# A change to a kernel

A Trainium2 kernel in Tile. Each change is traced through the code before it is run; then its result is given, and at the end why.

## The inputs

From the reference program:

~~~python
D_MODEL = 1024
BATCH = 1
SEQ = 2048
DEPTH = 1
DEC_BATCH = 8
DEC_SEQ = 1
PAST_LEN = 16384
PAGE_SIZE = 128
D_MIX = D_MODEL
POOL_WIDTH = D_MIX // 4
POOL_WINDOWS = (2, 4, 8, 16)
POOL_GROUPS = len(POOL_WINDOWS)
POOL_GROUP_DIM = POOL_WIDTH // POOL_GROUPS
POOL_BUF = max(POOL_WINDOWS) - 1
DN_WIDTH = D_MIX // 2
DN_HEAD_DIM = 128
DN_HEADS = DN_WIDTH // DN_HEAD_DIM
DN_CONV = 4
DN_CHUNK = 64
CONF_WIDTH = D_MIX - POOL_WIDTH - DN_WIDTH
CONF_HEADS = 4
CONF_HEAD_DIM = CONF_WIDTH // CONF_HEADS
CONF_WIDTH_K = 31
D_FF = 4 * D_MODEL
EPS = 1e-6
OFF_POOL = 0
OFF_QKV = OFF_POOL + POOL_WIDTH
OFF_Z = OFF_QKV + 3 * DN_WIDTH
OFF_B = OFF_Z + DN_WIDTH
OFF_A = OFF_B + DN_HEADS
OFF_GLU = OFF_A + DN_HEADS
N_IN = OFF_GLU + 2 * CONF_WIDTH
kernel_name = 'hybrid_pool_gdn_conformer_decoder_step'
_first_inputs = setup_inputs
_narrow_inputs = setup_inputs
~~~

The reference program's inputs, by name, type and shape:

~~~text
x_prompt: float32 [1, 2048, 1024]
x_sample: float32 [8, 1, 1024]
state_pool: float32 [1, 8, 15, 256]
state_qkv_conv: float32 [1, 8, 3, 1536]
state_delta: float32 [1, 8, 4, 128, 128]
state_conv: float32 [1, 8, 30, 256]
c_prompt: float32 [1, 1024]
c_sample: float32 [8, 1024]
w_ada: float32 [1, 1024, 6144]
b_ada: float32 [1, 6144]
g_norm1: float32 [1, 1024]
g_norm2: float32 [1, 1024]
w_in: float32 [1, 1024, 2824]
pool_w: float32 [1, 4, 64, 64]
pool_scale: float32 [1, 256]
qkv_conv_w: float32 [1, 4, 1536]
a_log: float32 [1, 4]
dt_bias: float32 [1, 4]
dn_norm_g: float32 [1, 128]
conf_dw_w: float32 [1, 31, 256]
conf_dw_b: float32 [1, 256]
conf_ln_g: float32 [1, 256]
conf_ln_b: float32 [1, 256]
conf_pw_w: float32 [1, 256, 256]
w_out: float32 [1, 1024, 1024]
w_ff1: float32 [1, 1024, 4096]
w_ff2: float32 [1, 4096, 1024]
g_final: float32 [1024]
~~~

## The kernel

This version passes the check below. Parts that the changes do not touch are left out, as marked.

~~~python
import math
from contextlib import ExitStack
import concourse.bass as bass
import concourse.tile as tile
from concourse import mybir
from concourse.masks import make_identity
from concourse._compat import with_exitstack
F32 = mybir.dt.float32
F32R = mybir.dt.float32r
BF16 = mybir.dt.bfloat16
I32 = mybir.dt.int32
AF = mybir.ActivationFunctionType
ALU = mybir.AluOpType
AX = mybir.AxisListType
P = 128
D = 1024
T = 2048
NS = 8
KT = D // P
NG = 4
GT = T // NG
# ... lines 22 to 24 left out
H = 4
# ... lines 26 to 28 left out
HP = 3000
HX = 2
AP = 50
TCARGS = dict(schedule_with_timeline_sim=True)
WB = 2
OP_PLAN = [(0, range(8)), (1, range(16)), (0, range(8, 16))]
EARLY = (0,)
EP = 10000
XP = 20000
MP = 10000
# ... lines 39 to 44 stand in the diff
    shape = list(ap.shape)
    shape.insert(axis, n)
    return ap.unsqueeze(axis).to_broadcast(shape)
@with_exitstack
def hybrid_trunk(
    ctx: ExitStack,
    tc: tile.TileContext,
    x_prompt, x_sample, state_pool, state_qkv_conv, state_delta, state_conv, c_prompt, c_sample,
    w_ada, b_ada, g_norm1, g_norm2, w_in, pool_w, pool_scale, qkv_conv_w, a_log, dt_bias,
    dn_norm_g, conf_dw_w, conf_dw_b, conf_ln_g, conf_ln_b, conf_pw_w, w_out, w_ff1, w_ff2, g_final,
    y_prompt, y_sample, np_prompt, np_sample, nq_prompt, nq_sample, nd_prompt, nd_sample,
    nc_prompt, nc_sample,
):
    nc = tc.nc
    PSUM = bass.MemoryType.PSUM
    xp = x_prompt[0]
    xs = x_sample.rearrange("b t d -> (b t) d")
    w_ada, w_in, w_out, w_ff1, w_ff2 = w_ada[0], w_in[0], w_out[0], w_ff1[0], w_ff2[0]
    cst = ctx.enter_context(tc.tile_pool(name="cst", bufs=1))
    wp = ctx.enter_context(tc.tile_pool(name="wp", bufs=2))
    xpool = ctx.enter_context(tc.tile_pool(name="xpool", bufs=4))
    dram = ctx.enter_context(tc.tile_pool(name="scr", bufs=1, space=bass.MemoryType.DRAM))
    g1_scr = dram.tile([KT, 9, P], F32, name="g1_scr")
    g2_scr = dram.tile([KT, 9, P], F32, name="g2_scr")
    y_scr = dram.tile([D, T], F32, name="y_scr")
    z_scr = dram.tile([512, T], F32, name="z_scr")
    x1_scr = dram.tile([T + NS, D], F32, name="x1_scr")
    g_scr = dram.tile([NG, 16, P], F32, name="g_scr")
    a_scr = dram.tile([NG, 8, 16, 16, 16], F32, name="a_scr")
    i_scr = dram.tile([NG, 8, 16, 16, 16], F32, name="i_scr")
    u_scr = dram.tile([32, P], F32, name="u_scr")
    ident = cst.tile([P, P], F32, name="ident")
    make_identity(nc, ident)
# ... lines 78 to 86 left out
    for e in range(2):
        nc.vector.reduce_sum(out=half[:, e:e + 1], in_=ident.rearrange("p (a e r) -> p e a r", e=2, r=16)[:, e], axis=AX.XY)
# ... lines 89 to 96 left out
    def rsqrt(v, n, w, tag):
# ... lines 98 to 101 left out
        for _ in range(3):
# ... lines 103 to 106 left out
    wcount, lo_share, wnum = [1], [LS], [0]
    def split_lo(lo, full, hi):
        wcount[0] += 1
        eng = nc.gpsimd if wcount[0] % lo_share[0] == 1 else nc.vector
        eng.tensor_tensor(out=lo, in0=full, in1=hi, op=ALU.subtract)
    wq = [nc.scalar]
    def load_raw(src):
        raw = wp.tile([P, KT, P], F32, tag="raw", name="raw")
        wnum[0] += 1
        (nc.sync if 2 < wnum[0] <= FIRST_SYNC else wq[0]).dma_start(out=raw, in_=src.rearrange("(k p) m -> p k m", p=P))
        return raw
    def load_unit(src, early=None):
        raw = load_raw(src)
        if early is None:
            hi = wp.tile([P, KT, P], F32R, tag="whi", name="whi", bufs=WB)
            lo = wp.tile([P, KT, P], F32R, tag="wlo", name="wlo", bufs=WB)
        else:
            hi = early.tile([P, KT, P], F32R, tag="kT", name="whi")
            lo = early.tile([P, KT, P], F32R, tag="BT", name="wlo")
        with tc.high_priority(offset=HP):
            nc.scalar.copy(out=hi, in_=raw)
            split_lo(lo, raw, hi)
        return hi, lo
    def unit_mm(ps, w, act, c0, n, pending=()):
        hi, lo = w
        i = 0
        for k in range(KT):
            for _ in pending:
                break
            ah, al = act[0][k][:, c0:c0 + n], act[1][k][:, c0:c0 + n]
            for a, b in ((hi, ah), (hi, al), (lo, ah)):
                nc.tensor.matmul(out=ps, lhsT=a[:, k, :], rhs=b, start=(i == 0), stop=(i == 3 * KT - 1))
                i += 1
    def norm_stats(xt, n, v):
        junk = junk_tile()
        nc.scalar.activation(out=junk[:n, 0:xt.shape[-1]], in_=xt[:n], func=AF.Square, accum_out=v)
    def row_rstd(v, n, w, tag):
        nc.vector.tensor_scalar(out=v, in0=v, scalar1=1.0 / D, scalar2=EPS, op0=ALU.mult, op1=ALU.add)
        return rsqrt(v, n, w, tag)
    def load_rows(src, n, xt=None):
        if xt is None:
            xt = xpool.tile([P, D], F32, tag="x", name="xt")
        nc.sync.dma_start(out=xt[:n], in_=src)
        return xt
    def rows_to_act(*args):
        for _ in rows_to_act_steps(0, *args):
            pass
    def rows_to_act_steps(prio, rows, act, col, part, trp, tmp):
        n = len(rows) * P
        for k in range(KT):
            with tc.high_priority(offset=prio):
# ... lines 158 to 160 left out
                full = tmp()[:, 0:n]
                pv = ps.rearrange("p a b -> p (a b)")[:, 0:n]
                A, sh = modT[:, 8 * part + 8 + k, 8:9], modT[:, 8 * part + k, 8:9]
                hi = act[0][k][:, col:col + n]
# ... lines 165 to 171 left out
    def sample_act(xt, part, trp):
        ps = trp()
        for k in range(KT):
            nc.tensor.transpose(ps[:, k, :], xt[:NS, k * P:(k + 1) * P], ident[:NS, :NS])
        full = sm.tile([P, KT, NS], F32, tag="fulls", name="fulls", bufs=1)
        nc.vector.tensor_tensor(out=full, in0=ps, in1=modT[:, 8 * part + 8:8 * part + 16, 0:8], op=ALU.mult)
        nc.vector.tensor_tensor(out=full, in0=full, in1=modT[:, 8 * part:8 * part + 8, 0:8], op=ALU.add)
        return full
    def put_samples(full, act, col):
        for k in range(KT):
            hi = act[0][k][:, col:col + NS]
            nc.scalar.copy(out=hi, in_=full[:, k, :])
            nc.vector.tensor_tensor(out=act[1][k][:, col:col + NS], in0=full[:, k, :], in1=hi, op=ALU.subtract)
    modT = cst.tile([P, 48, 9], F32, name="modT")
    ssq2 = cst.tile([P, 17, 2], F32, name="ssq2")
    nc.vector.memset(ssq2, 1.0)
    rs2 = cst.tile([P, 17], F32, name="rs2")
    with ExitStack() as ph1:
        p1 = ph1.enter_context(tc.tile_pool(name="p1", bufs=1))
        sm = ph1.enter_context(tc.tile_pool(name="sm", bufs=2))
        hp = ph1.enter_context(tc.tile_pool(name="hp", bufs=2 * KT + 2 * HX))
        cv = ph1.enter_context(tc.tile_pool(name="cv", bufs=2))
        din = ph1.enter_context(tc.tile_pool(name="din", bufs=6))
        d4 = ph1.enter_context(tc.tile_pool(name="d4", bufs=2))
        iv = ph1.enter_context(tc.tile_pool(name="iv", bufs=1))
        sc = ph1.enter_context(tc.tile_pool(name="sc", bufs=2))
        pmm = ph1.enter_context(tc.tile_pool(name="pmm", bufs=3, space=PSUM))
        ptr = ph1.enter_context(tc.tile_pool(name="ptr", bufs=2, space=PSUM))
        pdl = ph1.enter_context(tc.tile_pool(name="pdl", bufs=3, space=PSUM))
# ... lines 201 to 211 left out
        c9 = cv.tile([P, 527], F32, tag="th", name="c9")[0:72, 0:P]
        nc.sync.dma_start(out=c9[0:64], in_=c_sample.rearrange("b (k p) -> (b k) p", p=P))
        nc.sync.dma_start(out=c9[64:72], in_=c_prompt.rearrange("b (k p) -> (b k) p", p=P))
        cth = cv.tile([P, 527], F32, tag="acc", name="cth")[0:72, 0:P]
# ... lines 216 to 219 left out
        ps = tr_tile("ps_c")
        nc.tensor.transpose(ps[:, 0, 0:72], c9, ident[:72, :72])
        nc.scalar.activation(out=cT[:, :, 0:9], in_=ps[:, 0, 0:72].rearrange("p (b k) -> p k b", k=KT), func=AF.Copy, scale=0.5)
        brow = cv.tile([P, 527], F32, tag="s2", name="brow")
# ... lines 224 to 227 left out
        ps = tr_tile("ps_bT")
# ... lines 229 to 249 left out
            row = cv.tile([P, 527], F32, tag="raw", name="mrow")[:, 0:512]
# ... lines 251 to 254 left out
            msum = sm.tile([P, 4, 9], F32, tag="msum", name="msum")
# ... lines 256 to 325 left out
            th = cv.tile([P, 527], F32, tag="th", name="th")
# ... lines 327 to 342 left out
            raw = cv.tile([P, 527], F32, tag="raw", name="craw")
            acc = cv.tile([P, 527], F32, tag="acc", name="cacc")
# ... lines 345 to 357 left out
            s2 = cv.tile([P, 527], F32, tag="s2", name="s2")[:, 0:GT]
# ... lines 359 to 380 left out
            zg = cv.tile([P, 527], F32, tag="acc", name="zg")
            th = cv.tile([P, 527], F32, tag="th", name="zth")
# ... lines 383 to 411 left out
                junk = cv.tile([P, 527], F32, tag="s2", name="ljunk")
# ... lines 413 to 433 left out
                xx = cv.tile([P, 527], F32, tag="acc" if n > NS else "raw", name="swx")
                nc.vector.tensor_scalar(out=xx[:, 0:n], in0=pv, scalar1=lng[:, t, :], scalar2=lnb[:, t, :],
                                        op0=ALU.mult, op1=ALU.add)
                th = cv.tile([P, 527], F32, tag="th" if n > NS else "raw", name="swth")
# ... lines 438 to 449 left out
            th = cv.tile([P, 527], F32, tag="th", name="gth")
# ... lines 451 to 476 left out
                yt = cv.tile([P, 527], F32, tag="s2", name="yc")[:, 0:GT]
# ... lines 478 to 486 left out
            u = cv.tile([P, 527], F32, tag="raw", name="pu")
# ... lines 488 to 493 left out
            t1 = cv.tile([P, 527], F32, tag="acc", name="pt1")
            s = cv.tile([P, 527], F32, tag="s2", name="psm")
# ... lines 496 to 519 left out
            yt = cv.tile([P, 527], F32, tag="acc", name="ya")[:, 0:GT]
# ... lines 521 to 547 left out
            ba = cv.tile([P, 527], F32, tag="raw", name="ba")[0:16, 0:GT + NS]
# ... lines 549 to 576 left out
        def delta_prep(g, st):
            V, A = nc.vector, nc.scalar
            for hf in range(2):
# ... lines 580 to 587 left out
                QK = d4.tile([P, 8, P], F32, tag="QK", name="QK")
# ... lines 589 to 642 left out
                X = d4.tile([P, 8, P], F32, tag="X", name="X")
# ... lines 644 to 758 left out
            def finish(hf, osq):
                col0 = g * GT + hf * 256
                f = sm.tile([P, 8], F32, tag="of", name="of")
                V.tensor_scalar(out=f, in0=st['qsq'][hf], scalar1=4 * EPS, scalar2=EPS * DK, op0=ALU.add, op1=ALU.mult)
                V.scalar_tensor_tensor(out=f, in0=osq, scalar=1.0 / DK, in1=f, op0=ALU.mult, op1=ALU.add)
                fr = rsqrt(f, P, 8, "fr")
                o = st['q'][hf].rearrange("p h (c t) -> p c h t", c=2)
                zt = d4.tile([P, H, 256], F32, tag="X", name="zt")
                nc.sync.dma_start(out=zt, in_=z_scr[:, col0:col0 + 256].rearrange("(h p) t -> p h t", p=P))
                for c in range(2):
                    Q.tensor_tensor(out=o[:, c], in0=o[:, c], in1=bc(fr[:, 4 * c:4 * c + 4], 2, P), op=ALU.mult)
                    ps = dl_tile([P, 4, P], "ps_oT")
                    for h in range(H):
                        nc.tensor.transpose(ps[:, h, :], o[:, c, h, :], ident)
                    V.tensor_tensor(out=zt[:, :, c * P:(c + 1) * P], in0=ps, in1=zt[:, :, c * P:(c + 1) * P], op=ALU.mult)
                nc.sync.dma_start(out=y_scr[256:768, col0:col0 + 256].rearrange("(h p) t -> p h t", p=P), in_=zt)
# ... lines 775 to 797 left out
                t = cv.tile([P, 527], F32, tag="s2", name="rows")[:, 0:512].rearrange("p (a b) -> p a b", a=4)
# ... lines 799 to 809 left out
            hist = cv.tile([P, 527], F32, tag="raw", name="phist")
# ... lines 811 to 830 left out
                t_ = cv.tile([P, 527], F32, tag="raw", name="chist")
# ... lines 832 to 857 left out
                rowsC = cv.tile([P, 527], F32, tag="raw", name="rowsC")
# ... lines 859 to 916 left out
            o = sm.tile([P, 32], F32, tag="so", name="so", bufs=1)
# ... lines 918 to 957 left out
            ct = cv.tile([P, 527], F32, tag="raw", name="ct")[:, 0:256]
# ... lines 959 to 962 left out
                gs = cv.tile([P, 527], F32, tag="raw", name="gs1")[0:NS, 0:512]
                xr = cv.tile([P, 527], F32, tag="acc", name="xr")[0:NS, 0:512]
# ... lines 965 to 999 left out
                    gt = cv.tile([P, 527], F32, tag="th", name="g1")
# ... lines 1001 to 1005 left out
            gd = cv.tile([P, 527], F32, tag="acc", name="gated")[:, 0:512]
# ... lines 1007 to 1039 left out
                gr = cv.tile([P, 527], F32, tag="s2", name="gr")[0:72, 0:P]
                nc.scalar.copy(out=gr, in_=ps[0:72, i, :])
                nc.sync.dma_start(out=scr.rearrange("k j p -> (k j) p"), in_=gr)
        act, steps = load_act(0)
# ... lines 1044 to 1056 left out
        steps = ()
        cw = p1.tile([P, 12, 4], F32, name="cw")
        for q in range(3):
            rowsA = cv.tile([P, 527], F32, tag="th", name="rowsA")
# ... lines 1061 to 1065 left out
        rowsB = cv.tile([P, 527], F32, tag="s2", name="rowsB")[:, 0:2 * P]
# ... lines 1067 to 1072 left out
        ps = tr_tile("ps_chc")
# ... lines 1074 to 1109 left out
        wba_raw = sm.tile([P, KT, 8], F32, tag="wbar", name="wba_raw", bufs=1)
        nc.sync.dma_start(out=wba_raw, in_=w_in[:, BA0:BA0 + 8].rearrange("(k p) m -> p k m", p=P))
        wba = p1.tile([P, KT, 16], F32R, name="wba")
        nc.scalar.copy(out=wba[:, :, 0:8], in_=wba_raw)
        nc.vector.tensor_tensor(out=wba[:, :, 8:16], in0=wba_raw, in1=wba[:, :, 0:8], op=ALU.subtract)
        jobs = []
        for g in range(NG):
            st = {'dec': [], 'inv': []}
            jobs.append((None, g, st, None))
            def glu_jobs():
                for t in range(2):
                    jobs.append((w_in[:, GLG0 + t * P:GLG0 + (t + 1) * P], g, st, lambda g, st, pss, t=t: gate_unit(g, pss, t)))
                    jobs.append((w_in[:, GLA0 + t * P:GLA0 + (t + 1) * P], g, st, lambda g, st, pss, t=t: glu_unit(g, pss, t)))
            def pool_jobs():
                for t in range(2):
                    jobs.append((w_in[:, t * P:(t + 1) * P], g, st, lambda g, st, pss, t=t: pool_unit(g, pss, t)))
            def z_jobs(hs):
                for h in hs:
                    jobs.append((w_in[:, Z0 + h * P:Z0 + (h + 1) * P], g, st, lambda g, st, pss, h=h: z_unit(g, pss, h)))
            def kv_jobs():
                jobs.append((None, g, st, "gates"))
                for part, nm in ((1, 'kt'), (2, 'vt')):
                    jobs.append((None, g, st, nm))
                    for h in range(H):
                        c0 = QKV0 + (4 * part + h) * P
                        jobs.append((w_in[:, c0:c0 + P], g, st,
                                     lambda g, st, pss, h=h, part=part, nm=nm: kv_unit(g, pss, part, h, st[nm])))
            def q_jobs():
                jobs.append((None, g, st, 'q'))
                for h in range(H):
                    c0 = QKV0 + h * P
                    jobs.append((w_in[:, c0:c0 + P], g, st, lambda g, st, pss, h=h: q_unit(g, pss, h, st['q'], st['qsq'])))
# ... lines 1142 to 1149 left out
        for q, tiles in OP_PLAN:
            jobs.append((None, q, {}, "load_w"))
            for tt in tiles:
# ... lines 1153 to 1155 left out
                if tt >= 12 and first_last is None:
                    first_last = sum(j[0] is not None for j in jobs)
                jobs.append((y_scr[:, tt * P:(tt + 1) * P], 0, {},
                             lambda g, st, pss, tt=tt, q=q, done=done: op_unit(pss[0], tt, q, done)))
        w_jobs = [j[0] for j in jobs if j[0] is not None]
        wi = len(w_ready)
        scan = inv = smp = None
        for src, g, st, what in jobs:
            if src is not None:
                if wi == first_last:
                    finish_all(scan)
                if wi < len(w_jobs):
                    w_ready.append(load_unit(w_jobs[wi]))
                    wi += 1
                w = w_ready.pop(0)
                if wi >= len(w_jobs) - len(op_tiles) or wi == len(w_jobs):
                    while op_tiles and len(xres) < 2:
                        load_xres(*op_tiles.pop(0))
                start(what(g, st, [first_pss.pop(0)] if first_pss else project(g, act, w, steps)))
                tick()
            elif what is None:
# ... lines 1177 to 1179 left out
                else:
                    act, steps = load_act(g)
                st['qsq'] = [sm.tile([P, 8], F32, tag=f"qsq{hf}", name=f"qsq{g}_{hf}") for hf in range(2)]
            elif what == "gates":
# ... lines 1184 to 1188 left out
            elif what in ('kt', 'vt', 'q'):
                shape = [P, H, 256] if what == 'q' else [P, 2, H, P]
                st[what] = [din.tile(shape, F32, tag="din", name=f"{what}{g}_{hf}") for hf in range(2)]
# ... lines 1192 to 1199 left out
            elif what == "delta":
# ... lines 1201 to 1205 left out
                    rows_out([halo_q[:, i, :] for i in range(12)], 3, 1.0, nq_prompt[0, 0])
                    rows_out([halo_g[:, t, :] for t in range(2)], 30, 0.5, nc_prompt[0, 0])
            elif what == "load_w":
                if smp is None:
                    smp = samples()
                    start(smp)
                steps = ()
                with tc.high_priority(offset=AP):
                    act = load_w(g)
# ... lines 1215 to 1429 stand in the diff
        'g_final']
_OUTS = [(1, 2048, 1024), (8, 1, 1024), (1, 1, 15, 256), (1, 8, 15, 256), (1, 1, 3, 1536), (1, 8, 3, 1536),
         (1, 1, 4, 128, 128), (1, 8, 4, 128, 128), (1, 1, 30, 256), (1, 8, 30, 256)]
def kernel(**inputs):
# ... lines 1434 to 1440 stand in the diff
        arrays[f"in_{name}"] = a
        args.append(nc.dram_tensor(f"in_{name}", a.shape, mybir.dt.from_np(a.dtype), kind="ExternalInput").ap())
    for i, shape in enumerate(_OUTS):
        args.append(nc.dram_tensor(f"out_{i}", shape, F32, kind="ExternalOutput").ap())
    with tile.TileContext(nc, **TCARGS) as tc:
        hybrid_trunk(tc, *args)
    r = run_bass_kernel_spmd(nc, [arrays], core_ids=[0])
    return tuple(r.results[0][f"out_{i}"] for i in range(len(_OUTS)))
~~~

## The check

Each version is built for the chip and then run in the instruction-level simulator with its race detector on. The run must end, and the outputs must be finite and agree with the reference within bounds. A version can fail by a data race, a semaphore race, a deadlock, NaN or inf, wrong values, a read of memory that it has not written, or a refusal by the build. The simulator fills memory that was never written with NaN and refuses most reads of bytes that still belong to an earlier tile. Tile gives a tile its slot at its first write; tiles of one tag take their slots in the order in which the code first writes them, while other ready work may be reordered; a deadlock over slots is found when the kernel is built. The race detector takes semaphore waits and drains, with what follows from them, as order. Queue order serves between TensorE's matmuls and transposes, except in the row-tile case below; on another engine it does not order a compute instruction's write after an earlier compute instruction's read, whatever the distance. It also counts as data races, when nothing orders them, two engines on one PSUM bank and 32-partition quadrant, reads included; two matmuls from different row tiles of one tiling mode into one bank and quadrant; and two Pool instructions in which different Q7 cores both read or both write the same 16 partitions, the cores being counted from each operand's start partition. A wait on an engine's compute instruction covers its earlier compute instructions. Most reads of SBUF or PSUM bytes last written under another tensor's name are refused, padding included.

## Change 1, to the kernel above

~~~diff
--- before.py
+++ after.py
@@ -39,6 +39,10 @@
 FIRST_SYNC = 4
 FIRST_MODS = {0: (1,), 1: (3,)}
 LS = 3
+XB = 12
+AO = 4
+WE = 4
+TB = 8
 ORDER = ["gp01kq23"] * 4
 RSQRT_MAGIC = 1597463007.0
 def bc(ap, axis, n):
@@ -1215,215 +1219,372 @@
         while bg:
             tick()
     wq[0] = nc.sync
-    lo_share[0] = 100000
-    FG = [(0, 8), (8, 8)]
     NF = DFF // P
+    NP = NF // 2
+    A11, A12, A22, S1, S2, S3, S4 = range(7)
+    B11, B21, B22, T1, T2, T3, T4 = range(7)
+    P1, P6, P5, P2, P7, P3, P4 = (A11, B11), (S2, T2), (S1, T1), (A12, B21), (S3, T3), (S4, B22), (A22, T4)
+    PRODUCTS = ((P1, "x", True, False), (P6, "y", True, True), (P5, "v", True, False), (P2, "x", False, True),
+                (P7, "z", True, False), (P3, "v", False, True), (P4, "z", False, True))
+    LEFT_ORDER = [p[0][0] for p in PRODUCTS]
+    RIGHT_ORDER = [p[0][1] for p in PRODUCTS]
+    PAIRS = ((0, 0), (0, 1), (1, 0))
     with ExitStack() as ph2:
+        ao = ph2.enter_context(tc.tile_pool(name="ao", bufs=AO))
+        xa = ph2.enter_context(tc.tile_pool(name="xa", bufs=28 - XB))
+        we = ph2.enter_context(tc.tile_pool(name="we", bufs=WE))
+        wt = ph2.enter_context(tc.tile_pool(name="wt", bufs=4))
+        tp = ph2.enter_context(tc.tile_pool(name="tp", bufs=TB))
         f1 = ph2.enter_context(tc.tile_pool(name="f1", bufs=1))
-        sm = ph2.enter_context(tc.tile_pool(name="sm2", bufs=9))
-        w2p = ph2.enter_context(tc.tile_pool(name="w2p", bufs=2))
-        acp = ph2.enter_context(tc.tile_pool(name="acp", bufs=1))
-        ap = ph2.enter_context(tc.tile_pool(name="ap", bufs=3))
-        at = ph2.enter_context(tc.tile_pool(name="at", bufs=2))
-        hp = ph2.enter_context(tc.tile_pool(name="hp2", bufs=2 * KT))
-        pf2 = ph2.enter_context(tc.tile_pool(name="pf2", bufs=5, space=PSUM))
-        pf1 = ph2.enter_context(tc.tile_pool(name="pf1", bufs=3, space=PSUM))
-        g2 = f1.tile([P, D], F32, name="g2")
-        gf = f1.tile([P, D], F32, name="gf")
-        a32 = f1.tile([P, 2, 32], F32, name="a32")
-        nc.gpsimd.memset(a32, 0.0)
+        sm = ph2.enter_context(tc.tile_pool(name="sm2", bufs=2))
+        ph3 = ph2.enter_context(ExitStack())
+        xb = ph3.enter_context(tc.tile_pool(name="xb", bufs=XB))
+        psa = ph2.enter_context(tc.tile_pool(name="psa", bufs=3, space=PSUM))
+        psb = ph2.enter_context(tc.tile_pool(name="psb", bufs=5, space=PSUM))
+        V, A, Q = nc.vector, nc.scalar, nc.gpsimd
+        def bank(name, pool=None):
+            return (pool or psb).tile([P, 512], F32, tag="b" if pool is psa else "a", name=name)
+        def tmp(name):
+            return tp.tile([P, 512], F32, tag="t", name=name)
+        def add(eng, out, in0, in1):
+            eng.tensor_tensor(out=out, in0=in0, in1=in1, op=ALU.add)
+        def sub(eng, out, in0, in1):
+            eng.tensor_tensor(out=out, in0=in0, in1=in1, op=ALU.subtract)
+        def split(entry, full):
+            A.copy(out=entry[:, 0, :], in_=full)
+            sub(V, entry[:, 1, :], full, entry[:, 0, :])
+        def wtmp(name):
+            return wt.tile([P, 512], F32, tag="w", name=name)
+        def left_sums(a11, a12, a21, a22, tmp):
+            s1, s2, s3, s4 = (tmp(f"s{i}") for i in range(1, 5))
+            add(Q, s1, a21, a22)
+            sub(Q, s2, s1, a11)
+            sub(Q, s3, a11, a21)
+            sub(Q, s4, a12, s2)
+            return {A11: a11, A12: a12, A22: a22, S1: s1, S2: s2, S3: s3, S4: s4}
+        def right_ops(b11, b12, b21, b22, place):
+            out = {}
+            def put(o, full):
+                out[o] = place(o)
+                split(out[o], full)
+            put(B11, b11)
+            sub(Q, b11, b12, b11)
+            put(B22, b22)
+            sub(Q, b12, b22, b12)
+            sub(Q, b22, b22, b11)
+            put(T2, b22)
+            put(B21, b21)
+            put(T1, b11)
+            put(T3, b12)
+            sub(Q, b21, b21, b22)
+            put(T4, b21)
+            return out
+        a_scr = [[dram.tile([P, 4, 7, 256], F32, name=f"a_scr{g}_{p}") for p in range(NP)] for g in range(2)]
+        a_s = f1.tile([P, NF, NS], F32, name="a_s")
+        a32 = f1.tile([P, 2, 2, 32], F32, name="a32")
+        Q.memset(a32, 0.0)
         chunks = f1.tile([P, 256], F32, name="chunks")
+        xsT = f1.tile([P, KT, 32], F32, name="xsT")
+        Q.memset(xsT, 0.0)
+        def x_entry(i, name):
+            pool = xb if i < XB else xa
+            return pool.tile([P, 2, 512], F32R, tag="x", name=name)
+        def x_rows_of(gi, th, pool, tag):
+            rows = []
+            for i in range(4):
+                xt = pool.tile([P, D], F32, tag=tag, name="xt2")
+                t = 8 * gi + 4 * th + i
+                load_rows(x1_scr[t * P:(t + 1) * P, :], P, xt)
+                A.activation(out=xt, in_=xt, func=AF.Copy, scale=rs2[:, t:t + 1])
+                rows.append(xt)
+            return rows
+        def x_full(rows, k, th, f, ps):
+            Ak, sh = modT[:, 32 + k, 8:9], modT[:, 24 + k, 8:9]
+            for i in range(4):
+                nc.tensor.transpose(ps[:, i * P:(i + 1) * P], rows[i][:, k * P:(k + 1) * P], ident)
+            if th:
+                A.activation(out=f, in_=ps, func=AF.Identity, scale=Ak, bias=sh)
+            else:
+                V.tensor_scalar(out=f, in0=ps, scalar1=Ak, scalar2=sh, op0=ALU.mult, op1=ALU.add)
+        def x_ops(j, full):
+            order = []
+            def place(o):
+                order.append(o)
+                return x_entry(7 * j + len(order) - 1, "xo")
+            return right_ops(full[0, 0], full[0, 1], full[1, 0], full[1, 1], place)
+        def x_ops_first(rows, j):
+            full = {}
+            for kk in range(2):
+                for th in range(2):
+                    full[kk, th] = tmp("full")
+                    x_full(rows[th], j + 4 * kk, th, full[kk, th], bank("ps_h"))
+            return x_ops(j, full)
+        f_scr = [dram.tile([P, 2, 512], F32, name=f"f_scr{k}") for k in range(KT)]
+        def x_later(th):
+            rows = x_rows_of(1, th, xpool, "x")
+            for k in range(KT):
+                f = tmp("full")
+                x_full(rows, k, th, f, bank("ps_h", psa))
+                nc.sync.dma_start(out=f_scr[k][:, th, :], in_=f)
+        def x_ops_second(j):
+            full = {}
+            for kk in range(2):
+                ft = xpool.tile([P, 2, 512], F32, tag="x", name="ft")
+                nc.sync.dma_start(out=ft, in_=f_scr[j + 4 * kk])
+                full[kk, 0], full[kk, 1] = ft[:, 0, :], ft[:, 1, :]
+            return x_ops(j, full)
+        ring = [0]
+        def entry(slots):
+            pool, tag = slots[ring[0] % len(slots)]
+            ring[0] += 1
+            return pool.tile([P, 2, 512], F32R, tag=tag, name="wo")
+        RING1 = [(wp, "whi"), (wp, "wlo"), (we, "e"), (we, "e"), (wp, "whi"), (wp, "wlo")] + [(we, "e")] * (WE - 2)
+        def w1_load(p):
+            return [load_raw(w_ff1[:, (2 * p + i) * P:(2 * p + i + 1) * P]) for i in range(2)]
+        def w1_ops(raws):
+            with tc.high_priority(offset=HP):
+                r1, r2 = (r.rearrange("p k m -> p (k m)") for r in raws)
+                ops = left_sums(r1[:, 0:512], r1[:, 512:1024], r2[:, 0:512], r2[:, 512:1024], wtmp)
+                out = {}
+                for o in LEFT_ORDER:
+                    out[o] = entry(RING1)
+                    split(out[o], ops[o])
+            return out
+        def terms(ps, w, x, j, start, stop):
+            c = slice(j * P, j * P + P)
+            for i, (a, b) in enumerate(PAIRS):
+                nc.tensor.matmul(out=ps, lhsT=w[:, a, c], rhs=x[:, b, :], start=start and i == 0, stop=stop and i == 2,
+                                 skip_group_check=True)
+        def unit(w, x):
+            b = {n: bank("ps_" + n) for n in "xyvz"}
+            got = {}
+            for n, ((l, r), name, first, last) in enumerate(PRODUCTS):
+                for j in range(4):
+                    terms(b[name], w[l], x[j][r], j, first and j == 0, last and j == 3)
+                if n == 0:
+                    s = tmp("s")
+                    A.copy(out=s, in_=b["x"])
+                elif n == 1:
+                    u2 = tmp("u2")
+                    add(V, u2, b["y"], s)
+                elif n == 2:
+                    t5 = tmp("t5")
+                    add(V, t5, b["v"], u2)
+                elif n == 3:
+                    got[0] = tmp("c11")
+                    A.activation(out=got[0], in_=b["x"], func=AF.Relu)
+                elif n == 4:
+                    add(V, t5, b["z"], t5)
+                    got[3] = t5
+                elif n == 5:
+                    got[1] = tmp("c12")
+                    add(V, got[1], b["v"], u2)
+                else:
+                    add(V, u2, b["z"], u2)
+                    got[2] = u2
+            return got
+        def unit_by_k(w, x_of):
+            b = [bank(f"ps_{n}", psb if n < 5 else psa) for n in range(7)]
+            for j in range(4):
+                x = x_of(j)
+                for n, ((l, r), *_) in enumerate(PRODUCTS):
+                    terms(b[n], w[l], x[r], j, j == 0, j == 3)
+            s, u2, t5 = tmp("s"), tmp("u2"), tmp("t5")
+            A.copy(out=s, in_=b[0])
+            add(V, u2, b[1], s)
+            add(V, t5, b[2], u2)
+            add(V, s, b[3], s)
+            A.activation(out=s, in_=s, func=AF.Relu)
+            c12 = tmp("c12")
+            add(V, c12, b[5], t5)
+            add(V, t5, b[4], t5)
+            add(V, u2, b[4], u2)
+            add(V, u2, b[6], u2)
+            return {0: s, 1: c12, 2: u2, 3: t5}
+        def a_ops(gi, p, c):
+            Q.tensor_tensor(out=c[0], in0=c[0], in1=c[0], op=ALU.mult)
+            for i in (2, 1, 3):
+                V.scalar_tensor_tensor(out=c[i], in0=c[i], scalar=0.0, in1=c[i], op0=ALU.max, op1=ALU.mult)
+            ops = left_sums(c[0], c[2], c[1], c[3], tmp)
+            for o in LEFT_ORDER:
+                e = ao.tile([P, 4, 2, P], F32R, tag="a", name="ae")
+                full = ops[o].rearrange("p (j t) -> p j t", j=4)
+                A.copy(out=e[:, :, 0, :], in_=full)
+                sub(V, e[:, :, 1, :], full, e[:, :, 0, :])
+                nc.sync.dma_start(out=a_scr[gi][p][:, :, o, :], in_=e.bitcast(F32).rearrange("p j a t -> p j (a t)"))
+        def sample_unit(p, raws):
+            ps = bank("ps_s1", psa)[:, 0:256]
+            for i in range(2):
+                for k in range(KT):
+                    q = slice(32 * (k % 4), 32 * (k % 4) + 32)
+                    nc.tensor.matmul(out=ps[q, i * P:(i + 1) * P], lhsT=xsT[:, k, :], rhs=raws[i][:, k, :],
+                                     start=(k < 4), stop=(k >= 4), skip_group_check=True)
+            row = tmp("srow")
+            A.copy(out=row[:, 0:256], in_=ps)
+            pt = bank("ps_s2", psa)[:, 0:256]
+            for i in range(2):
+                nc.tensor.transpose(pt[:, i * P:(i + 1) * P], row[:, i * P:(i + 1) * P], ident)
+            msum = sm.tile([P, 2, NS], F32, tag="ms2", name="ms2")
+            V.tensor_reduce(out=msum, in_=pt.rearrange("p (i q j) -> p i j q", i=2, q=4)[:, :, 0:NS, :], op=ALU.add, axis=AX.X)
+            V.scalar_tensor_tensor(out=a_s[:, 2 * p:2 * p + 2, :], in0=msum, scalar=0.0, in1=msum, op0=ALU.max, op1=ALU.mult)
+        with tc.high_priority(offset=800):
+            rows = [x_rows_of(0, 0, xpool, "x"), x_rows_of(0, 1, ao, "a")]
+            xs_ops = [x_ops_first(rows, j) for j in range(4)]
+        raws = w1_load(0)
+        w = w1_ops(raws)
+        for gi in range(2):
+            for p in range(NP):
+                w_now = w
+                if gi == 0 or p < NP - 1:
+                    raws = w1_load((p + 1) % NP)
+                    if gi or p == NP - 1:
+                        sample_unit((p + 1) % NP, raws)
+                    w = w1_ops(raws)
+                if p == 0 and gi:
+                    xs_ops = []
+                    def x_of(j):
+                        xs_ops.append(x_ops_second(j))
+                        return xs_ops[j]
+                    c = unit_by_k(w_now, x_of)
+                elif p in (0, NP - 1):
+                    c = unit_by_k(w_now, lambda j: xs_ops[j])
+                else:
+                    c = unit(w_now, xs_ops)
+                a_ops(gi, p, c)
+                if gi == 0 and p in (3, 6):
+                    x_later(p // 3 - 1)
+                if gi == 0 and p == 8:
+                    xt = load_rows(x1_scr[T:T + NS, :], NS)
+                    A.activation(out=xt[:NS], in_=xt[:NS], func=AF.Copy, scale=rs2[:NS, 16:17])
+                    full = sample_act(xt, 3, lambda: psa.tile([P, KT, NS], F32, tag="b", name="ps_hs"))
+                    V.tensor_copy(out=xsT[:, :, 0:NS], in_=full)
+        KB = 2
+        NB = NP // KB
+        g2, gf = (xpool.tile([P, D], F32, tag="x", name=n) for n in ("g2", "gf"))
         for k in range(KT):
             nc.sync.dma_start(out=g2[:, k * P:(k + 1) * P], in_=g2_scr[k, 8:9, :].to_broadcast([P, P]))
         nc.sync.dma_start(out=gf, in_=g_final.unsqueeze(0).to_broadcast([P, D]))
-        def group(gi):
-            t0, ntile = FG[gi]
-            last = gi == len(FG) - 1
-            n = ntile * P + (NS if last else 0)
-            nb = -(-n // 512)
-            w = n // nb
-            return t0, ntile, last, n, [(i * w, w) for i in range(nb)]
-        def ff_act(gi):
-            t0, ntile, last, n, _ = group(gi)
-            so = NS if last else 0
-            hi, lo = [], []
-            for k in range(KT):
-                hi.append(hp.tile([P, GF], F32R, tag="h", name="fhi"))
-                lo.append(hp.tile([P, GF], F32R, tag="h", name="flo"))
-            if last:
-                xt = load_rows(x1_scr[T:T + NS, :], NS)
-                nc.scalar.activation(out=xt[:NS], in_=xt[:NS], func=AF.Copy, scale=rs2[:NS, 16:17])
-                put_samples(sample_act(xt, 3, lambda: pf1.tile([P, KT, NS], F32, tag="f1", name="ps_hs")), (hi, lo), 0)
-            ff_rows(gi, (hi, lo), 0, ff_load(gi, 0))
-            return hi, lo
-        def ff_load(gi, a):
-            t0 = FG[gi][0]
-            rows = []
-            for tt in range(a, a + 4):
-                xt = load_rows(x1_scr[(t0 + tt) * P:(t0 + tt + 1) * P, :], P)
-                nc.scalar.activation(out=xt, in_=xt, func=AF.Copy, scale=rs2[:, t0 + tt:t0 + tt + 1])
-                rows.append(xt)
-            return rows
-        def ff_rows(gi, act, a, rows):
-            so = NS if group(gi)[2] else 0
-            pool, tag = (pf2, "f2") if a and gi else (pf1, "f1")
-            rows_to_act(rows, act, so + a * P, 3, lambda: pool.tile([P, 4, P], F32, tag=tag, name="ps_h"), lambda: at.tile([P, 512], F32, tag="q", name="full"))
-        GF = max(group(gi)[3] for gi in range(len(FG)))
-        with tc.high_priority(offset=800):
-            act = ff_act(0)
-            ff_rows(0, act, 4, ff_load(0, 4))
-        for gi in range(len(FG)):
-            t0, ntile, last, n, blocks = group(gi)
-            so = NS if last else 0
-            acc = [acp.tile([P, D], F32, tag=f"acc{i}", name=f"acc{i}") for i in range(ntile)]
-            def ff1(ft, spare=False):
-                w = load_unit(w_ff1[:, ft * P:(ft + 1) * P])
-                if spare:
-                    ah, al = (xpool.tile([P, D], F32R, tag="x", name="aa") for _ in range(2))
+        halves = (slice(0, 512), slice(512, 1024))
+        ph3.close()
+        r2 = ph2.enter_context(tc.tile_pool(name="r2", bufs=4))
+        ai = ph2.enter_context(tc.tile_pool(name="ai", bufs=2 * KB))
+        RING2 = [(r2, "o")] * 4 + [(ao, "a")] * AO + [(wp, "whi"), (wp, "wlo")] * 2 + [(we, "e")] * WE
+        ring[0] = 0
+        def w2_ops(p):
+            raws = []
+            for i in range(2):
+                raw = wp.tile([P, D], F32, tag="raw", name="raw2")
+                nc.sync.dma_start(out=raw, in_=w_ff2[(2 * p + i) * P:(2 * p + i + 1) * P, :])
+                raws.append(raw)
+            Q.tensor_copy(out=a32[:, p % 2, :, 0:NS], in_=a_s[:, 2 * p:2 * p + 2, :])
+            ps = bank("ps_s3", psa)[:, 0:256]
+            for j in range(4):
+                for i in range(2):
+                    nc.tensor.matmul(out=ps[32 * j:32 * j + 32], lhsT=a32[:, p % 2, i, :], rhs=raws[i][:, 256 * j:256 * j + 256],
+                                     start=(i == 0), stop=(i == 1))
+            if p == 0:
+                A.copy(out=chunks, in_=ps)
+            else:
+                add(V, chunks, ps, chunks)
+            with tc.high_priority(offset=HP):
+                for raw in raws:
+                    Q.tensor_tensor(out=raw, in0=raw, in1=g2, op=ALU.mult)
+                return right_ops(*(raw[:, s] for raw in raws for s in halves), lambda o: entry(RING2))
+        def a_load(gi, j, p):
+            tiles = []
+            for o, n in ((0, 4), (4, 3)):
+                e = ai.tile([P, n, 2, P], F32R, tag=f"i{n}", name="ai")
+                nc.sync.dma_start(out=e.bitcast(F32).rearrange("p o a t -> p o (a t)"), in_=a_scr[gi][p][:, j, o:o + n, :])
+                tiles.append(e)
+            return tiles
+        acc = {}
+        def x1_load(gi, j):
+            for th in range(2):
+                t = 8 * gi + 4 * th + j
+                acc[t] = xa.tile([P, D], F32, tag="x", name="acc")
+                load_rows(x1_scr[t * P:(t + 1) * P, :], P, acc[t])
+        def block(gi, j, w, a):
+            b = {n: bank("ps_" + n) for n in "xyvz"}
+            t1, t2 = 8 * gi + j, 8 * gi + 4 + j
+            c11, c12, c21, c22 = acc[t1][:, halves[0]], acc[t1][:, halves[1]], acc[t2][:, halves[0]], acc[t2][:, halves[1]]
+            for n, ((l, r), name, first, last) in enumerate(PRODUCTS):
+                ps = b[name]
+                for q in range(KB):
+                    at_ = a[q][l // 4][:, l % 4]
+                    for i, (x, y) in enumerate(PAIRS):
+                        nc.tensor.matmul(out=ps, lhsT=at_[:, x, :], rhs=w[q][r][:, y, :],
+                                         start=first and q == 0 and i == 0, stop=last and q == KB - 1 and i == 2,
+                                         skip_group_check=True)
+                if n == 0:
+                    s = tmp("s")
+                    A.copy(out=s, in_=ps)
+                elif n == 1:
+                    u2 = tmp("u2")
+                    add(V, u2, ps, s)
+                    add(Q, c12, c12, u2)
+                    add(Q, c21, c21, u2)
+                elif n == 2:
+                    add(V, s, ps, u2)
+                    add(Q, c22, c22, s)
+                elif n == 3:
+                    add(V, c11, ps, c11)
+                elif n == 4:
+                    add(V, c22, ps, c22)
+                elif n == 5:
+                    add(V, c12, ps, c12)
                 else:
-                    aa = ap.tile([P, 2, GF], F32R, tag="aa", name="aa")
-                    ah, al = (aa[:, x, so:so + ntile * P] for x in range(2))
-                raw = w2p.tile([P, D], F32, tag="raw2", name="raw2", bufs=2)
-                nc.sync.dma_start(out=raw, in_=w_ff2[ft * P:(ft + 1) * P, :])
-                pools = W2T[ft - NF + 2] if last and ft >= NF - 2 else ((w2p, "w2h"), (w2p, "w2l"))
-                wh, wl = (pool.tile([P, D], F32R, tag=tag, name=nm, bufs=2) for (pool, tag), nm in zip(pools, ("w2h", "w2l")))
-                for bi, (o, c) in enumerate(blocks):
-                    ps = pf1.tile([P, 512], F32, tag="f1", name="ps_f1")
-                    unit_mm(ps[:, 0:c], w, act, o, c)
-                    q = at.tile([P, 512], F32, tag="q", name="sq")[:, 0:c]
-                    nc.scalar.activation(out=q, in_=ps[:, 0:c], func=AF.Relu)
-                    if spare:
-                        e = max(o, so)
-                        qv, hi, lo = q[:, e - o:c], ah[:, e - so:o + c - so], al[:, e - so:o + c - so]
-                    else:
-                        qv, hi, lo = q, aa[:, 0, o:o + c], aa[:, 1, o:o + c]
-                    nc.scalar.activation(out=hi, in_=qv, func=AF.Square)
-                    nc.vector.tensor_tensor(out=q, in0=q, in1=q, op=ALU.mult)
-                    nc.vector.tensor_tensor(out=lo, in0=qv, in1=hi, op=ALU.subtract)
-                    if bi == 0:
-                        nc.scalar.copy(out=wh, in_=raw)
-                        split_lo(wl, raw, wh)
-                        if last:
-                            nc.gpsimd.tensor_copy(out=a32[:, ft % 2, 0:NS], in_=q[:, 0:NS])
-                        yield
-                    if last and bi == 2:
-                        pss = pf2.tile([P, 512], F32, tag="f2", name="ps_smp")[:, 0:256]
-                        for j in range(4):
-                            nc.tensor.matmul(out=pss[32 * j:32 * j + 32], lhsT=a32[:, ft % 2, :], rhs=raw[:, 256 * j:256 * j + 256],
-                                             start=True, stop=True)
-                        if ft == 0:
-                            nc.scalar.copy(out=chunks, in_=pss)
-                        else:
-                            nc.vector.tensor_tensor(out=chunks, in0=pss, in1=chunks, op=ALU.add)
-                yield ah, al, wh, wl
-            def whole(gen):
-                next(gen)
-                return next(gen)
-            PAIRS = ((0, 0), (0, 1), (1, 0))
-            def products(ps, res, tt, s):
-                c = slice(tt * P, tt * P + P)
-                terms = [((ah, al)[x][:, c], (wh, wl)[y][:, s]) for ah, al, wh, wl in res for x, y in PAIRS]
-                for i, (a, w) in enumerate(terms):
-                    nc.tensor.matmul(out=ps, lhsT=a, rhs=w, start=(i == 0), stop=(i == len(terms) - 1))
-                return ps
-            halves = (slice(0, 512), slice(512, 1024))
-            def ff2(b, res):
-                for tt in range(ntile):
-                    for s in halves:
-                        pv = products(pf2.tile([P, 512], F32, tag="f2", name="ps_f2"), res, tt, s)
-                        dst = acc[tt][:, s]
-                        if b == 0:
-                            nc.scalar.copy(out=dst, in_=pv)
-                        else:
-                            nc.vector.tensor_tensor(out=dst, in0=pv, in1=dst, op=ALU.add)
-            def square_sum(x, out):
-                junk = at.tile([P, 512], BF16, tag="junk", name="junk", bufs=1)
-                nc.scalar.activation(out=junk[:x.shape[0]], in_=x, func=AF.Square, accum_out=out)
-            def rows_rstd(v, w):
-                sq = sm.tile([P, w], F32, tag=f"sq{w}", name="sq")
-                nc.vector.tensor_tensor(out=sq, in0=v[:, :, 0], in1=v[:, :, 1], op=ALU.add)
-                return row_rstd(sq, P, w, f"nr{w}")
-            def out_rows(tt):
-                return y_prompt[0, (t0 + tt) * P:(t0 + tt + 1) * P, :] if tt < ntile else y_sample.rearrange("b t d -> (b t) d")
-            def finish(res):
-                for tt in range(ntile):
-                    xt = load_rows(x1_scr[(t0 + tt) * P:(t0 + tt + 1) * P, :], P)
-                    v = sm.tile([P, 1, 2], F32, tag="nv1", name="fv")
-                    for hf, s in enumerate(halves):
-                        pv = products(pf2.tile([P, 512], F32, tag="f2", name="ps_f2"), res, tt, s)
-                        dst = acc[tt][:, s]
-                        nc.vector.tensor_tensor(out=dst, in0=pv, in1=dst, op=ALU.add)
-                        nc.gpsimd.tensor_tensor(out=dst, in0=dst, in1=g2[:, s], op=ALU.mult)
-                        nc.vector.tensor_tensor(out=xt[:, s], in0=xt[:, s], in1=dst, op=ALU.add)
-                        square_sum(xt[:, s], v[:, 0, hf:hf + 1])
-                    r = rows_rstd(v, 1)
-                    for s in halves:
-                        nc.vector.scalar_tensor_tensor(out=xt[:, s], in0=xt[:, s], scalar=r, in1=gf[:, s],
-                                                       op0=ALU.mult, op1=ALU.mult)
-                        nc.sync.dma_start(out=out_rows(tt)[:, s], in_=xt[:, s])
-            def add_residual(a, gate, m, r0):
-                xt = load_rows(x1_scr[r0:r0 + m, :], m)
-                nc.gpsimd.tensor_tensor(out=a[:m], in0=a[:m], in1=gate[:m], op=ALU.mult)
-                nc.vector.tensor_tensor(out=a[:m], in0=a[:m], in1=xt[:m], op=ALU.add)
-            def finish_last(res, batches):
-                for batch in batches:
-                    v = sm.tile([P, len(batch), 2], F32, tag=f"nv{len(batch)}", name="fv")
-                    if ntile in batch:
-                        nc.vector.memset(v, 1.0)
-                    for i, tt in enumerate(batch):
-                        m, x = (P, acc[tt]) if tt < ntile else (NS, accs)
-                        if tt < ntile:
-                            gated = w2p.tile([P, D], F32, tag="raw2", name="gated", bufs=2)
-                        for hf, s in enumerate(halves):
-                            if tt < ntile:
-                                pv = products(pf2.tile([P, 512], F32, tag="f2", name="ps_f2"), res, tt, s)
-                                nc.vector.tensor_tensor(out=gated[:, s], in0=pv, in1=g2[:, s], op=ALU.mult)
-                                nc.vector.tensor_tensor(out=x[:, s], in0=gated[:, s], in1=x[:, s], op=ALU.add)
-                            square_sum(x[:m, s], v[:m, i, hf:hf + 1])
-                            nc.gpsimd.tensor_tensor(out=x[:m, s], in0=x[:m, s], in1=gf[:m, s], op=ALU.mult)
-                    with tc.high_priority(offset=800):
-                        r = rows_rstd(v, len(batch))
-                        for i, tt in enumerate(batch):
-                            m, x = (P, acc[tt]) if tt < ntile else (NS, accs)
-                            for hf, s in enumerate(halves):
-                                if hf:
-                                    nc.scalar.activation(out=x[:m, s], in_=x[:m, s], func=AF.Copy, scale=r[:m, i:i + 1])
-                                else:
-                                    nc.vector.tensor_scalar(out=x[:m, s], in0=x[:m, s], scalar1=r[:m, i:i + 1],
-                                                            scalar2=None, op0=ALU.mult)
-                                nc.sync.dma_start(out=out_rows(tt)[:, s], in_=x[:m, s])
-            W2T = (((wp, "whi"), (wp, "wlo")), ((wp, "raw"), (wp, "raw")))
-            nb2 = NF // 2
-            first = [ff1(0), ff1(1)]
-            for gen in first:
-                next(gen)
-            if gi:
-                ff_rows(gi, act, 4, rows)
-            res = [next(gen) for gen in first]
-            for b in range(nb2 - 2):
-                res.append(whole(ff1(2 * b + 2)))
-                ff2(b, [res.pop(0), res.pop(0)])
-                res.append(whole(ff1(2 * b + 3)))
-            if last:
-                res.append(whole(ff1(NF - 2)))
-                res.append(whole(ff1(NF - 1, True)))
-                for tt in range(ntile):
-                    add_residual(acc[tt], g2, P, (t0 + tt) * P)
-                gs = wp.tile([P, D], F32, tag="whi", name="gs", bufs=WB)
-                nc.sync.dma_start(out=gs[0:NS].rearrange("j (k p) -> j k p", k=KT),
-                                  in_=g2_scr[:, 0:NS, :].rearrange("k j p -> j k p"))
-                accs = w2p.tile([P, D], F32, tag="raw2", name="accs", bufs=2)
-                for j in range(4):
-                    nc.sync.dma_start(out=accs[0:NS, 256 * j:256 * j + 256], in_=chunks[32 * j:32 * j + NS])
-                add_residual(accs, gs, NS, T)
-                finish_last(res, ((0, 1, 2), (ntile, 3, 4), (5, 6), (7,)))
-            else:
-                res.append(whole(ff1(NF - 2)))
-                ff2(nb2 - 2, [res.pop(0), res.pop(0)])
-                res.append(whole(ff1(NF - 1)))
-                with tc.high_priority(offset=AP):
-                    act, rows = ff_act(gi + 1), ff_load(gi + 1, 4)
-                finish(res)
+                    add(V, c21, ps, c21)
+        def square_sum(x, out):
+            junk = tmp("junk").bitcast(BF16)[:, 0:x.shape[-1]]
+            A.activation(out=junk[:x.shape[0]], in_=x, func=AF.Square, accum_out=out)
+        def final(tiles):
+            v = sm.tile([P, len(tiles), 2], F32, tag=f"nv{len(tiles)}", name="fv")
+            if tiles[0][1] < P:
+                V.memset(v, 1.0)
+            for i, (x, m, _) in enumerate(tiles):
+                for hf, s in enumerate(halves):
+                    square_sum(x[:m, s], v[:m, i, hf:hf + 1])
+            sq = sm.tile([P, len(tiles)], F32, tag=f"sq{len(tiles)}", name="sq")
+            add(V, sq, v[:, :, 0], v[:, :, 1])
+            r = row_rstd(sq, P, len(tiles), f"nr{len(tiles)}")
+            for i, (x, m, dst) in enumerate(tiles):
+                for s in halves:
+                    V.scalar_tensor_tensor(out=x[:m, s], in0=x[:m, s], scalar=r[:m, i:i + 1], in1=gf[:m, s],
+                                           op0=ALU.mult, op1=ALU.mult)
+                    nc.sync.dma_start(out=dst[:, s], in_=x[:m, s])
+        def samples_out():
+            gs, accs, xr = (xpool.tile([P, D], F32, tag="x", name=n) if n != "xr" else wp.tile([P, D], F32, tag="raw", name=n)
+                            for n in ("gs", "accs", "xr"))
+            nc.sync.dma_start(out=gs[0:NS].rearrange("j (k p) -> j k p", k=KT),
+                              in_=g2_scr[:, 0:NS, :].rearrange("k j p -> j k p"))
+            for j in range(4):
+                nc.sync.dma_start(out=accs[0:NS, 256 * j:256 * j + 256], in_=chunks[32 * j:32 * j + NS])
+            load_rows(x1_scr[T:T + NS, :], NS, xr)
+            Q.tensor_tensor(out=accs[:NS], in0=accs[:NS], in1=gs[:NS], op=ALU.mult)
+            add(V, accs[:NS], accs[:NS], xr[:NS])
+            final([(accs, NS, y_sample.rearrange("b t d -> (b t) d"))])
+        tiles = [(gi, j) for gi in range(2) for j in range(4)]
+        w = [w2_ops(q) for q in range(KB)]
+        steps = [(nb, gi, j) for nb in range(NB) for gi, j in tiles]
+        a = [a_load(0, 0, q) for q in range(KB)]
+        x1_load(0, 0)
+        for i, (nb, gi, j) in enumerate(steps):
+            a_now, w_now = a, w
+            if i + 1 < len(steps):
+                nb2, gi2, j2 = steps[i + 1]
+                a = [a_load(gi2, j2, KB * nb2 + q) for q in range(KB)]
+                if nb2 == 0:
+                    x1_load(gi2, j2)
+            if (gi, j) == tiles[0] and nb + 1 < NB:
+                w_next = [w2_ops(KB * (nb + 1) + q) for q in range(KB)]
+            if (gi, j) == tiles[-1]:
+                w = w_next
+            block(gi, j, w_now, a_now)
+            if nb == NB - 1:
+                if i == len(steps) - len(tiles) + 1:
+                    samples_out()
+                rows = [8 * gi + j, 8 * gi + 4 + j]
+                final([(acc[t], P, y_prompt[0, t * P:(t + 1) * P, :]) for t in rows])
 _INS = ['x_prompt', 'x_sample', 'state_pool', 'state_qkv_conv', 'state_delta', 'state_conv', 'c_prompt', 'c_sample',
         'w_ada', 'b_ada', 'g_norm1', 'g_norm2', 'w_in', 'pool_w', 'pool_scale', 'qkv_conv_w', 'a_log', 'dt_bias',
         'dn_norm_g', 'conf_dw_w', 'conf_dw_b', 'conf_ln_g', 'conf_ln_b', 'conf_pw_w', 'w_out', 'w_ff1', 'w_ff2',
@@ -1434,7 +1595,7 @@
     import numpy as np
     import concourse.bacc as bacc
     from concourse.bass_utils import run_bass_kernel_spmd
-    nc = bacc.Bacc("TRN2", target_bir_lowering=False, num_devices=1)
+    nc = bacc.Bacc("TRN2", target_bir_lowering=False, num_devices=1, dynamic_dma_scratch_size=2048)
     arrays, args = {}, []
     for name in _INS:
         a = np.ascontiguousarray(inputs[name])
~~~

### Trace

1. Hunks in order.
   - Constants `XB=12, AO=4, WE=4, TB=8`.
   - The FFN phase is rewritten: new pools `ao, xa, we, wt, tp, xb, r2, ai` beside `f1` and `sm2`, and PSUM `psa` 3 plus `psb` 5. There are two stages: W1 products spilled to DRAM `a_scr`, then W2 products accumulated into `acc`. `f_scr` holds the second group's activations. Samples go through `xsT`, `a_s`, `a32`, `chunks`.
   - `Bacc` gains `dynamic_dma_scratch_size=2048`.

2. PSUM count: 3 + 5 = 8 banks, one 2 KiB bank per tile, with the first phase's pools (3 + 2 + 3) closed. `unit_by_k` takes five of tag "a" and two of tag "b", so 5 ≤ 5 and 2 ≤ 3. `unit` and `block` take four of five.

3. SBUF in KiB.
   - wp: raw, whi and wlo, two each of 4, gives 24. xpool 16, ao 16, xa 16×4 = 64, we 16, wt 8, tp 16.
   - f1: 1024 + 512 + 1024 + 1024 B = 3.5. sm2 about 1, xb 48. Sum about 212.5, plus `cst`, whose printed tiles come to about 2.5.
   - Against 224 − 2 = 222 this fits; against 208 it would not, which explains the scratch change. The rest of `cst` is left out, so the total cannot be closed.
   - After `ph3.close()`, r2 is 16 and ai is 4×4 + 4×3 = 28; 44 ≤ 48. xb is the last SBUF pool opened, so closing it leaves the SBUF stack in order.

4. Algebra. `left_sums`: S1=A21+A22, S2=S1−A11, S3=A11−A21, S4=A12−S2. `right_ops` in place: b11 becomes B12−B11=T1, b12 becomes B22−B12=T3, b22 becomes B22−T1=T2, and b21 becomes B21−T2=T4 after `put(B21, b21)`. Each put comes before the overwrite of its source.
   - `unit`: u2=P6+P1, t5=P5+u2, then +P7 gives C22. Bank v ends as P5+P3, so c12=u2+P5+P3. Bank z ends as P7+P4, so C21=u2+P7+P4. With T4=B21−T2 these signs are right.
   - `unit_by_k`: b[3]+s=C11; b[5]+t5=C12; t5+b[4]=C22; u2+b[4]+b[6]=C21. Right.
   - `block`: c12 gets u2 and v; c21 gets u2 and z(P7+P4); c22 gets P5+u2 and z(P7); c11 gets x(P1+P2). n=4 reads z before P4 is added, as needed.

5. Is a mid-group read or restart wrong? `start=first and j == 0` with `i == 0` clears the bits once per bank. P2 into x, P3 into v and P4 into z use start False, so the bits stay set and they add. The Trainium skill's PSUM page allows a synchronised read of a partial sum in the middle of a group. Tile orders the read of `b["x"]` before P2's write, and `skip_group_check=True` is present.

6. Layouts. W1: `r1[:, 0:512]` is k 0..3 by 128 columns, and slice c=j·128 picks k=j; x pairs it with `j + 4 * kk`. The activation call `left_sums(c[0], c[2], c[1], c[3])` transposes the blocks, since rows are now tokens: (t0,m2) is C21=c[2]. Right. `a_scr` is [128,4,7,256]; writes are [128,4,256], reads [128,4,256] and [128,3,256]. Index l=4 (S2) lands in tile 1, position 0. LEFT_ORDER covers all seven, so no byte is read unwritten.

7. Ring 1: eight slots, seven entries per p. Entry 8 (tag whi) reuses entry 0; tag e holds 2,3,6,7 and then entry 10 reuses 2. The next w waits only on unit p, whose inputs are all written. `tp`: s,u2,t5,c11,c12,s1..s4 is nine tiles, and s is dead after u2, so eight are live against TB=8. The next unit's s waits for a split through `ao`, which drains by DMA. No cycle.

8. x entries: 28 = 12 + 16. For group 1, p=0, `x_ops_second(j)` reuses entries of group 0's p=15, which runs `unit_by_k` and frees them by j. `x_later` runs at p=3 and p=6, giving th 0 and 1, so `f_scr` is complete before its reads. `ft` takes two of four xpool slots.

9. Ring 2: 16 slots, 14 live. Entries 16 to 27 wait for the last block of nb, coded later. Could that deadlock? Those blocks need only psb's tag "a", the tags "t", "i4", "i3", in the first nb the `acc` tiles of `xa`, and finished entries; `w2_ops` writes none of these (its PSUM tile is psa "b"). Ready blocks proceed. `acc` needs 16 tiles in 16 xa slots. xpool: g2, gf, gs, accs = 4; xr comes from wp. Just enough.

10. Samples. `xsT` is zeroed, then 0:8 is written at p=8, before `sample_unit(0)` at p=15; group 1 covers 1 to 15. `start=(k < 4)` fires once per quadrant for each i; i=1 clears bits only, and the i=0 data stays. All use the full 128 rows, so no different row tiles arise. The 256 columns of `row` that are read are fully written, and the transpose view (i q j) sums over q. `a_s` is complete before `a32` copies it. The matmul on `raws` is coded before the Pool multiply by g2, so the sample path is ungated and later multiplied by `gs`. `chunks` is finished before `samples_out` in the last nb.

11. Legality. Pool touches only SBUF. Vector instructions take at most one PSUM input. `e.bitcast(F32)` makes the DMA a plain fp32 copy from sync, avoiding the cast that HWDGE lacks. Whether the builder wants a rounded producer for the reloaded F32R tile is not printed; the bytes were rounded before the spill. `V, A, Q` become names of the enclosing function; where `Q` in `finish` is bound is left out.

12. `final`: the samples' v is memset to 1.0 before partial rows are written; full tiles write all rows. `junk` as BF16 holds 1024 columns and 512 are used. `rsqrt` scratch is left out, but the earlier phase's `sm` also had two bufs.

13. Does the 2 KiB scratch starve a SWDGE DMA? The printed DMAs all go through sync or scalar; none is issued from gpsimd. Left-out lines cannot be judged.

14. No fault follows from the printed lines. The riskiest access is the reuse of the closed xb by r2 and ai, ordered by Tile's tracking and sized 44 against 48. Next come the SBUF total and the F32R reload. The forecast is a pass, with a build refusal as the main alternative.

Verdict before the run: it passes the check (chance of passing: 77 in 100).

### Result

The version passed the check. It also gave the right result on a Trainium2 chip.

## Why change 1 passed

A near version deadlocked:

~~~text
DeadlockException: Deadlock detected!
Tile xt_14464 (needed by I-14465, InstDMACopy from kernel.py::153) is waiting for a slot of tag 'x' of pool 'xpool' (bufs=4); all of that tag's slots are held by xt2_14296, xt2_14299, xt2_14302, xt2_14305.
Tile raw_14534 (needed by I-14535, InstDMACopy from kernel.py::120) is waiting for a slot of tag 'raw' (without tag= or offset=, a tile's tag is its name) of pool 'wp' (bufs=2); all of that tag's slots are held by raw_14292, raw_14294.
Tile ae_14436 (needed by I-14437, InstTensorCopy from kernel.py::1388) is waiting for a slot of tag 'a' of pool 'ao' (bufs=4); all of that tag's slots are held by xt2_14308, xt2_14311, xt2_14314, xt2_14317.
[cut]
~~~

From that version to this one (the hunks that bear on the fault; 4 others are left out):

~~~diff
--- before.py
+++ after.py
@@ -1279,35 +1290,48 @@
             pool = xb if i < XB else xa
             return pool.tile([P, 2, 512], F32R, tag="x", name=name)
-        def x_rows_of(gi):
+        def x_rows_of(gi, th, pool, tag):
             rows = []
-            for tt in range(8):
-                pool, tag = (xpool, "x") if tt < 4 else (ao, "a")
+            for i in range(4):
                 xt = pool.tile([P, D], F32, tag=tag, name="xt2")
-                t = 8 * gi + tt
+                t = 8 * gi + 4 * th + i
                 load_rows(x1_scr[t * P:(t + 1) * P, :], P, xt)
                 A.activation(out=xt, in_=xt, func=AF.Copy, scale=rs2[:, t:t + 1])
                 rows.append(xt)
             return rows
-        def x_ops(gi, rows, j):
+        def x_full(rows, k, th, f, ps):
+            Ak, sh = modT[:, 32 + k, 8:9], modT[:, 24 + k, 8:9]
+            for i in range(4):
+                nc.tensor.transpose(ps[:, i * P:(i + 1) * P], rows[i][:, k * P:(k + 1) * P], ident)
+            if th:
+                A.activation(out=f, in_=ps, func=AF.Identity, scale=Ak, bias=sh)
+            else:
+                V.tensor_scalar(out=f, in0=ps, scalar1=Ak, scalar2=sh, op0=ALU.mult, op1=ALU.add)
+        def x_ops(j, full):
+            order = []
+            def place(o):
+                order.append(o)
+                return x_entry(7 * j + len(order) - 1, "xo")
+            return right_ops(full[0, 0], full[0, 1], full[1, 0], full[1, 1], place)
+        def x_ops_first(rows, j):
             full = {}
             for kk in range(2):
-                k = j + 4 * kk
-                Ak, sh = modT[:, 32 + k, 8:9], modT[:, 24 + k, 8:9]
                 for th in range(2):
-                    ps = bank("ps_h", psa if gi else psb)
-                    for i in range(4):
-                        nc.tensor.transpose(ps[:, i * P:(i + 1) * P], rows[4 * th + i][:, k * P:(k + 1) * P], ident)
-                    f = tmp("full")
-                    if th:
-                        A.activation(out=f, in_=ps, func=AF.Identity, scale=Ak, bias=sh)
-                    else:
-                        V.tensor_scalar(out=f, in0=ps, scalar1=Ak, scalar2=sh, op0=ALU.mult, op1=ALU.add)
-                    full[kk, th] = f
-            ops = right_sums(full[0, 0], full[0, 1], full[1, 0], full[1, 1], tmp)
-            out = {}
-            for n, o in enumerate(RIGHT_ORDER):
-                out[o] = x_entry(7 * j + n, "xo")
-                split(out[o], ops[o])
-            return out
+                    full[kk, th] = tmp("full")
+                    x_full(rows[th], j + 4 * kk, th, full[kk, th], bank("ps_h"))
+            return x_ops(j, full)
+        f_scr = [dram.tile([P, 2, 512], F32, name=f"f_scr{k}") for k in range(KT)]
+        def x_later(th):
+            rows = x_rows_of(1, th, xpool, "x")
+            for k in range(KT):
+                f = tmp("full")
+                x_full(rows, k, th, f, bank("ps_h", psa))
+                nc.sync.dma_start(out=f_scr[k][:, th, :], in_=f)
+        def x_ops_second(j):
+            full = {}
+            for kk in range(2):
+                ft = xpool.tile([P, 2, 512], F32, tag="x", name="ft")
+                nc.sync.dma_start(out=ft, in_=f_scr[j + 4 * kk])
+                full[kk, 0], full[kk, 1] = ft[:, 0, :], ft[:, 1, :]
+            return x_ops(j, full)
         ring = [0]
         def entry(slots):
@@ -1405,41 +1429,34 @@
             V.scalar_tensor_tensor(out=a_s[:, 2 * p:2 * p + 2, :], in0=msum, scalar=0.0, in1=msum, op0=ALU.max, op1=ALU.mult)
         with tc.high_priority(offset=800):
-            rows = x_rows_of(0)
-            xs_ops = [x_ops(0, rows, j) for j in range(4)]
+            rows = [x_rows_of(0, 0, xpool, "x"), x_rows_of(0, 1, ao, "a")]
+            xs_ops = [x_ops_first(rows, j) for j in range(4)]
         raws = w1_load(0)
         w = w1_ops(raws)
         for gi in range(2):
-            if gi:
-                xt = load_rows(x1_scr[T:T + NS, :], NS)
-                A.activation(out=xt[:NS], in_=xt[:NS], func=AF.Copy, scale=rs2[:NS, 16:17])
-                full = sample_act(xt, 3, lambda: psa.tile([P, KT, NS], F32, tag="b", name="ps_hs"))
-                V.tensor_copy(out=xsT[:, :, 0:NS], in_=full)
-                sample_unit(0, raws)
-                w = w1_ops(raws)
             for p in range(NP):
                 w_now = w
                 if gi == 0 or p < NP - 1:
                     raws = w1_load((p + 1) % NP)
-                    if (gi, p) != (0, NP - 1):
-                        if gi:
-                            sample_unit(p + 1, raws)
-                        w = w1_ops(raws)
-                if p == 0:
-                    if gi:
-                        nxt = []
-                        def x_of(j):
-                            nxt.append(x_ops(1, rows, j))
-                            return nxt[j]
-                        c = unit_by_k(w_now, x_of)
-                        xs_ops = nxt
-                    else:
-                        c = unit_by_k(w_now, lambda j: xs_ops[j])
-                elif p == NP - 1:
-                    if gi == 0:
-                        rows = x_rows_of(1)
+                    if gi or p == NP - 1:
+                        sample_unit((p + 1) % NP, raws)
+                    w = w1_ops(raws)
+                if p == 0 and gi:
+                    xs_ops = []
+                    def x_of(j):
+                        xs_ops.append(x_ops_second(j))
+                        return xs_ops[j]
+                    c = unit_by_k(w_now, x_of)
+                elif p in (0, NP - 1):
                     c = unit_by_k(w_now, lambda j: xs_ops[j])
                 else:
                     c = unit(w_now, xs_ops)
                 a_ops(gi, p, c)
+                if gi == 0 and p in (3, 6):
+                    x_later(p // 3 - 1)
+                if gi == 0 and p == 8:
+                    xt = load_rows(x1_scr[T:T + NS, :], NS)
+                    A.activation(out=xt[:NS], in_=xt[:NS], func=AF.Copy, scale=rs2[:NS, 16:17])
+                    full = sample_act(xt, 3, lambda: psa.tile([P, KT, NS], F32, tag="b", name="ps_hs"))
+                    V.tensor_copy(out=xsT[:, :, 0:NS], in_=full)
         KB = 2
         NB = NP // KB
~~~

The easiest place to break is the hand-over from group 0 to group 1. A tile keeps its slot until its last use, and tiles of one tag are first written in code order (the stated Tile rule).

The near version ran `rows = x_rows_of(1)` at p = 15, filling all four `xpool` and all four `ao` slots, before `a_ops(0, 15)`. Those rows' last readers were the `x_ops(1, rows, j)` calls of the next group. The message shows `ae_14436` waiting for `ao` and `xt_14464` for `xpool`, both held by `xt2` tiles.

The cycle then likely closes two ways, since the message is cut. The readers' `tmp("full")` tiles follow the tag "t" tiles that the `ae` splits must free. Their `ps_h` banks follow `ps_hs`, which needs `xt_14464`. `raw_14292` and `raw_14294` stay held because `sample_unit(0, raws)` needs that same load.

Here `x_later` runs at p = 3 and 6 with four rows in `xpool` only, and sends the result to `f_scr`. `x_ops_second` reloads it with `ft` and needs no row, `ao` slot, `tmp` or PSUM bank. The sample load moves to p == 8, after both `x_later` calls in code, so `xsT` has its writer before `sample_unit(0)`.

The trace in hindsight. The forecast was right. Step 8 decided it: `f_scr` is complete before its reads, and `ft` takes two of four `xpool` slots per j; step 10 places the `xsT` writer. Neither says that group 1 rows no longer sit in `ao` while `a_ops` runs.

Step 7 is false for one trip: "whose inputs are all written". At gi = 1, p = 0, `w1_ops` is coded before `x_ops_second` writes the operands of that unit. Its count for `tp` is false too: `c[1]` goes in as `a21`, which `left_sums` does not return, so it is dead after `s3`. Seven tiles then wait for splits, not eight, and the next unit's `s` can take a slot without waiting for a split.

Step 14 is false in its ranking: "The riskiest access is the reuse of the closed xb". The near failure lay in rows held across the group change.

Steps 3, 11, 12 and 13 rested partly on left-out lines. The pass settles the space total, the reloaded F32R tile and the small DMA scratch for this kernel.

To carry over. When tiles are loaded ahead for a later phase, check for each of their tags that every tile coded between the load and its last reader, on which that reader depends by data, slot or tag order, can still get a slot, including the scratch and PSUM tiles those readers need.
